# A change to a kernel

A Trainium2 kernel in Tile. Each change is traced through the code before it is run; then its result is given, and at the end why.

## The inputs

From the reference program:

~~~python
D_MODEL = 1024
BATCH = 1
SEQ = 512
DEPTH = 1
MIX_WIDTH = D_MODEL
MLSTM_WIDTH = MIX_WIDTH // 2
ATTN_WIDTH = MIX_WIDTH - MLSTM_WIDTH
MLSTM_HEADS = 4
MLSTM_HEAD_DIM = MLSTM_WIDTH // MLSTM_HEADS
MLSTM_QKV_BLOCK = 4
MLSTM_CONV = 5
MLSTM_CHUNK = 64
ATTN_HEAD_DIM = 64
ATTN_HEADS = ATTN_WIDTH // ATTN_HEAD_DIM
DILATED_PATTERNS = ((128, 1), (512, 4), (2048, 16))
ATTN_BLOCK = 64
REL_BUCKETS = 32
REL_MAX_DIST = 1024
N_EXPERTS = 16
EC_CAPACITY_FACTOR = 2
D_FF_EXPERT = 2 * D_MODEL
NORM_EPS = 1e-6
N_MOD = 6
PROJ_WIDTHS = (MLSTM_WIDTH, MLSTM_WIDTH, MLSTM_HEADS, MLSTM_HEADS, MLSTM_HEADS, MLSTM_HEADS,
               ATTN_WIDTH, ATTN_WIDTH, ATTN_WIDTH)
PROJ_TOTAL = sum(PROJ_WIDTHS)
DEPTH_2 = 2
N_META = 16
CHUNK = 128
PAD = (-N_META) % CHUNK
RET_HEADS = 4
RET_DK = 48
RET_DV = 96
RET_QK = RET_HEADS * RET_DK
RET_W = RET_HEADS * RET_DV
POOL_WINDOWS = (2, 4, 8, 16)
POOL_GROUP = 64
POOL_W = len(POOL_WINDOWS) * POOL_GROUP
FOX_HEADS = 6
FOX_DH = 64
def setup_inputs(seed=0):
    out = dict(first_inputs(seed))
    for name, value in second_inputs(seed + 1).items():
        if name != "x":
            out[name + "_2"] = value
    return out
def setup_inputs(seed=0):
    import zlib
    import numpy as np
    out = dict(_drawn_inputs(seed))
    spreads = {}
    factors = {'b_ada': 2.781,
     'norm1_g': 7.167,
     'conv_b': 5.921,
     'b_igate': 8.0,
     'mlstm_norm_g': 8.0,
     'mlstm_skip': 8.0,
     'q_norm_g': 8.0,
     'k_norm_g': 8.0,
     'rel_bias': 4.047,
     'norm2_g': 7.776,
     'b_router': 8.0,
     'ln_emb_g_2': 5.21,
     'ln_emb_b_2': 5.007,
     'ret_gn_g_2': 8.0,
     'ln1_g_2': 3.84,
     'ln1_b_2': 3.758,
     'ln2_g_2': 4.111,
     'ln2_b_2': 3.891}
    for name, (base, spread) in spreads.items():
        noise = np.random.default_rng([zlib.crc32(name.encode()), seed]).standard_normal(out[name].shape)
        drawn = base * np.exp(spread * noise) if base else spread * noise
        out[name] = jnp.asarray(drawn.astype(out[name].dtype))
    for name, factor in factors.items():
        out[name] = (out[name] * factor).astype(out[name].dtype)
    return out
~~~

## The kernel

This version passes the check below. Parts that the changes do not touch are left out, as marked.

~~~python
import math
from contextlib import ExitStack
import numpy as np
import concourse.bass as bass
import concourse.bacc as bacc
import concourse.tile as tile
from concourse import mybir
from concourse.bass_utils import run_bass_kernel_spmd
F32 = mybir.dt.float32
F32R = mybir.dt.float32r
AF = mybir.ActivationFunctionType
OP = mybir.AluOpType
AX = mybir.AxisListType
# ... lines 14 to 40 left out
class _Cols:
    def __init__(self):
        self.at, self.parts, self.n = {}, [], 0
    def add(self, name, arr):
        full = np.zeros((128, arr.shape[1]), np.float32)
        full[:arr.shape[0]] = arr
        self.at[name] = (self.n, arr.shape[1])
        self.parts.append(full)
        self.n += arr.shape[1]
    def done(self):
        return np.ascontiguousarray(np.concatenate(self.parts, axis=1))
MIX_ORDER = [0, 1, 2, 3, 4, 7, 5, 8, 6, 9, 12, 13, 14, 15, 10, 11]
GATE_ROWS = {"if": 0, "ib": 32, "ff": 64, "fb": 96}
def _bucket_consts():
# ... lines 55 to 62 left out
    mult = (n <= 64).astype(int) + ((n <= 256) & (n % 4 == 0)) + (n % 16 == 0)
    oh[32] = np.where(mult > 0, np.log(np.maximum(mult, 1)), NEG)
    return oh
def _host(inp):
    a = {k: np.asarray(v) for k, v in inp.items()}
    A = {}
# ... lines 69 to 78 left out
    xm, op, aq, ak, av = w[:, :512], w[:, 512:1024], w[:, 1040:1552], w[:, 1552:2064], w[:, 2064:2576]
# ... lines 80 to 83 left out
    blk = np.zeros((128, 12, 128), np.float32)
# ... lines 85 to 93 left out
        A[n] = np.ascontiguousarray(
            a[s][0].reshape(NE, 8, 128, 4, 512).transpose(0, 3, 2, 1, 4)).reshape(NE * 4, 128, 4096)
# ... lines 96 to 172 left out
    A["c_slot"] = np.concatenate([np.tile(np.arange(64.0), (128, 1)), (p % 64)[:, None]], axis=1).astype(np.float32)
# ... lines 174 to 194 left out
    return A, c.at
def _drain(g):
    for _ in g:
# ... lines 198 to 217 stand in the diff
        if w is not None:
            job.open += 1
            self.tails.append((self.now + w, job, g))
    def _tail(self, t):
        self.tails.remove(t)
        self.tail(t[2], t[1])
        self._close(t[1])
    def _close(self, job):
        job.open -= 1
        if job.open == 0:
            self.done.update(job.keys)
    def _one(self):
        idle = not (self.cur or self.jobs)
        for t in list(self.tails):
            if idle or t[0] <= self.now:
                self._tail(t)
                return 0.0
# ... lines 235 to 244 stand in the diff
            self._close(j)
            return 0.0
        if c is None:
            return None
        self.now += c
        return c
    def step(self, us):
        while us > 0 and self.left():
            c = self._one()
            if c is None:
                return
            us -= c
    def until(self, key, flush=False):
        while key not in self.done:
            if not self.left():
                raise RuntimeError(f"no job {key}")
            t = next((t for t in self.tails if key in t[1].keys), None) if flush and self.cur is None else None
# ... lines 262 to 285 left out
class _K:
    def __init__(self, nc, tc, A, at, out, dbg=None):
        self.nc, self.tc, self.A, self.at, self.out = nc, tc, A, at, out
        self.dbg = dbg or {}
        self.flip = 0
    def col(self, name, i=0, n=1, p=128):
        o = self.at[name][0]
        return self.cols[:p, o + i:o + i + n]
# ... lines 294 to 298 left out
    def split_w(self, w, n):
        nc = self.nc
        hi = self.spl.tile([128, 1024], F32R, name="whi", tag="whi", bufs=self.nspl)
        lo = self.spl.tile([128, 1024], F32R, name="wlo", tag="wlo", bufs=self.nspl)
        nc.scalar.activation(hi[:, :n], w, AF.Copy)
        nc.vector.tensor_sub(lo[:, :n], w, hi[:, :n].bitcast(F32))
        return hi, lo
# ... lines 306 to 310 left out
        nc, tc, A = self.nc, self.tc, self.A
# ... lines 312 to 326 left out
    def pool(self, name, **k):
        return self.tc.tile_pool(name=name, bufs=1, reuse_waits="tile", **k)
    def consts(self):
        nc, A = self.nc, self.A
        self.cols = self.cp.tile([128, A["cols"].shape[1]], F32, name="cols")
        nc.scalar.dma_start(self.cols, A["cols"])
        self.ident = self.cp.tile([128, 128], F32, name="ident")
# ... lines 334 to 340 left out
        self.mod = self.cp.tile([128, 48], F32, name="mod")
        self.zero32 = self.cp.tile([128, 1], F32, name="zero")
        nc.vector.memset(self.zero32, 0.0)
    def rsqrt(self, r, x, scale, eps, c=1.0, tmp=None):
        nc = self.nc
        t = self.wk("rs")[:r.shape[0], :r.shape[1]] if tmp is None else tmp
        eps, ev = eps
        nc.scalar.activation(t, x, AF.Ln, bias=eps, scale=scale)
        nc.scalar.activation(r, t, AF.Exp, scale=-0.5)
        nc.scalar.activation(t, r, AF.Square)
        nc.vector.scalar_tensor_tensor(t, x, ev / scale, t, op0=OP.add, op1=OP.mult)
        nc.vector.tensor_scalar(t, t, -0.5 * scale * c, 1.5 * c, op0=OP.mult, op1=OP.add)
        nc.vector.tensor_mul(r, r, t)
    def affine(self, i, scale, g):
        self.nc.vector.scalar_tensor_tensor(self.am[:, 8 * i:8 * i + 8], self.mod[:, scale:scale + 8], 1.0, g,
                                            op0=OP.add, op1=OP.mult)
    def first_mixer(self, ctx, mid, keep):
        nc, A, h = self.nc, self.A, self.h
        ident, ones, mod = self.ident, self.ones, self.mod
        xs = lambda k: h[:, k, 16:L2]
        pool = lambda n, c=ctx, **k: c.enter_context(self.pool(n, **k))
        rp = pool("rr", keep)
        rr = rp.tile([128, 512], F32, name="rr")
        self.slot = rp.tile([128, 65], F32, name="slot")
        wr = rp.tile([128, 8, 16], F32, name="wr")
        self.br = rp.tile([16, 1], F32, name="br")
        mix = self.h2 = pool("mix", mid).tile([128, 8, 512], F32, name="mix")
        am = self.am = self.cp.tile([128, 16], F32, name="am")
        self.rp, self.ringcols, self.rbufs = pool("rp1"), 2048, 4
# ... lines 370 to 372 left out
        sqp = pool("sq1")
        inner = ExitStack()
# ... lines 375 to 381 stand in the diff
        xn = [t8("xn0"), t8("xn1")]
        for j in range(2):
            nc.sync.dma_start(xn[j][:, :, :512], A["xT"][:, 4 * j:4 * j + 4])
        xnk = lambda k: xn[k // 4][:, k % 4, :512]
# ... lines 386 to 402 stand in the diff
                nc.scalar.activation(row, ps, AF.Copy)
                yield 2.0
                pc = sps()
                for q in range(4):
                    nc.tensor.transpose(pc[:, tsl[q]], row[:, tsl[q]], ident)
                m = mod[:, 4 * n:4 * n + 4]
                nc.vector.tensor_reduce(m, pc.rearrange("p (q j c) -> p q j c", q=4, j=4)[:, :, :, 0], AX.X, OP.add)
                nc.vector.tensor_add(m, m, self.col("b_ada", 4 * n, 4))
            def run(ws):
                ps = sps()
                for half in range(2):
                    for j in range(4):
                        nc.tensor.matmul(ps[32 * j:32 * j + 32], sc[:, 4 * half + j], ws[half][:, 512 * j:512 * j + 512],
# ... lines 416 to 424 stand in the diff
            sq = wk("sq")
            nc.scalar.activation(sq, xnk(k), AF.Square)
            nc.tensor.matmul(ss, ones, sq, start=(k == 0), stop=(k == 7))
            if k == 3:
                sg = p1.tile([128, 8], F32, name="sgc")
                nc.scalar.activation(sg, self.col("c", 0, 8), AF.Sigmoid)
                nc.vector.tensor_mul(sc[:, :, 0], sg, self.col("c", 0, 8))
        self.lnexp()
        r = wk("r")
        nc.scalar.activation(r, ss, AF.Ln, bias=self.eps6, scale=1.0 / D)
        nc.scalar.activation(r, r, AF.Exp, scale=-0.5)
        for k in range(8):
            nc.vector.tensor_mul(xnk(k), xnk(k), r)
        X = tuple(xp.tile([128, 8, 512], F32R, name="x" + p, tag="x" + p) for p in ("hi", "lo"))
        M = p1.tile([36, 512], F32, name="M")
        acol = p1.tile([128, 4, 36], F32, name="acol")
        gcol = p1.tile([128, 4, 36], F32, name="gcol")
        cache = {}
        def dense(m, ev, *a):
            def prep():
                c, j = divmod(m + 1, 2)
                if m == 0 or j == 0:
# ... lines 447 to 462 stand in the diff
                state.extend([pc, dps()])
                yield from self.mmh(state[1], slice(0, 512), [(pc, k, k, 128) for k in range(4)], X, part=0)
            def run2(_):
                pc, ps = state
# ... lines 467 to 474 stand in the diff
            nc.vector.tensor_scalar(G, ps[0:36], self.col("b_igate", p=36), None, op0=OP.add)
            nc.vector.tensor_scalar(f, ps[64:100], self.col("b_fgate", p=36), None, op0=OP.add)
            nc.vector.scalar_tensor_tensor(af, f, -1.0, f, op0=OP.mult, op1=OP.max)
            nc.scalar.activation(af, af, AF.Exp, scale=-1.0)
            nc.scalar.activation(af, af, AF.Ln, bias=1.0)
# ... lines 480 to 483 left out
            for r, st in ((slice(0, 4), 1), (slice(32, 36), -1)):
# ... lines 485 to 487 left out
                nc.vector.scalar_tensor_tensor(R2[64 + r.start:64 + r.stop], f[r], -1.0, M[r], op0=OP.mult, op1=OP.subtract)
            yield 14.0
            pt = sps()
            for t in range(4):
                nc.tensor.transpose(pt[:, 128 * t:128 * t + 100], R2[:, tsl[t]], ident[:100, :100])
# ... lines 493 to 505 stand in the diff
            nc.vector.tensor_scalar(cv, xm[:, i, 0:512], cw(0), self.col("conv_b", i), op0=OP.mult, op1=OP.add)
            for j in range(1, 5):
                nc.vector.scalar_tensor_tensor(cv, xm[:, i, j:j + 512], cw(j), cv, op0=OP.mult, op1=OP.add)
            nc.scalar.activation(sv, cv, AF.Sigmoid)
            nc.vector.tensor_mul(xc[:, i, :512], cv, sv)
            if i == 3:
                yield 1.0
                for t in range(4):
                    pv = sps()
                    for g in range(4):
                        nc.tensor.matmul(pv[:, tsl[g]], xm[:, g, 2 + 128 * t:130 + 128 * t], blk[:, 8 + g], start=True, stop=True)
                    nc.vector.tensor_copy(vtv[:, t, :, 0:128], pv.rearrange("p (g c) -> p g c", g=4))
                    yield 1.0
        def ev_o(ps, i):
# ... lines 520 to 526 stand in the diff
            dst = at[n]
            raw, sq = wk("raw"), wk("sq")
            nc.scalar.activation(sq, ps, AF.Square)
            nc.vector.tensor_scalar(raw, ps, self.col(n + "g"), None, op0=OP.mult)
            yield 1.2
            pn = sps()
            nc.tensor.matmul(pn, blk64, sq, start=True, stop=True)
# ... lines 534 to 537 left out
            nc.vector.tensor_mul(d[:, :, ::-1] if n == "q" else d, v3(raw), v3(sq))
        def values(c):
# ... lines 540 to 545 stand in the diff
                    at["v"] = t8("v")
                for t in range(4):
                    ps = dps()
                    for k in range(8):
                        a, b = pcs[k // 4]
                        o = slice(256 * (k % 4), 256 * (k % 4) + 256)
                        nc.tensor.matmul(ps[:, :256], X[0][:, k, tsl[t]], a[:, o], start=(k == 0), stop=False)
                        nc.tensor.matmul(ps[:, :256], X[0][:, k, tsl[t]], b[:, o], start=False, stop=False)
# ... lines 554 to 591 stand in the diff
                adas()
        for i in range(4):
            dense(9 + 2 * i, ev_qk, i, "q")
            dense(10 + 2 * i, ev_qk, i, "k")
# ... lines 596 to 599 left out
        for c in range(2):
            S.until(("ada", c), True)
            S.until(("ada", 2 + c), True)
            s = slice(4 * c, 4 * c + 4)
            nc.vector.scalar_tensor_tensor(am[:, s], mod[:, 8 + 4 * c:12 + 4 * c], 1.0, self.col("n1", 4 * c, 4), op0=OP.add, op1=OP.mult)
            for k in range(4 * c, 4 * c + 4):
                x = xnk(k)
                nc.scalar.activation(X[0][:, k], x, AF.Identity, scale=am[:, k:k + 1], bias=mod[:, k:k + 1])
                nc.vector.tensor_scalar(x, x, am[:, k:k + 1], mod[:, k:k + 1], op0=OP.mult, op1=OP.add)
                nc.vector.tensor_sub(X[1][:, k], x, X[0][:, k].bitcast(F32))
        ready = []
# ... lines 611 to 620 left out
        def rec_unit(g, t):
            q, k, hs, ms = qkh[g]
# ... lines 623 to 695 left out
        def att_unit(pr, t):
# ... lines 697 to 701 left out
            for hh in range(2):
                lg, mx = wk("lg"), pw.tile([128, 4], F32, name="mx", tag="mx", bufs=8)
# ... lines 704 to 749 left out
        wraw = []
        halves = [slice(0, 256), slice(256, 512)]
        def wout(m, rs):
            def run(pc):
                ps = dps()
                n = slice(rs[0].start, rs[-1].stop)
                yield from self.mmh(ps, n, [(pc, k, k, 128) for k in range(8)], Y, order)
                for r in rs:
                    x = xs(m)[:, r]
# ... lines 759 to 765 stand in the diff
            sq = small()
            nc.scalar.activation(sq, xs(m)[:, r], AF.Square)
            yield 1.5
            nc.tensor.matmul(ss2[r.start][:, :256], ones, sq, start=(m == 0), stop=(m == 7))
# ... lines 770 to 783 stand in the diff
                    active.remove(g)
            S.step(STEP1)
            if not S.left() and Y is None:
                Y = tuple(xp.tile([128, 8, 512], F32R, name="y" + p, tag="x" + p) for p in ("hi", "lo"))
                for c in range(4):
                    w = self.ring()
                    nc.sync.dma_start(w.rearrange("p (m c) -> p m c", m=2), A["wout"][2 * c:2 * c + 2].rearrange("m p c -> p m c"))
                    wraw.append(w)
                for m in range(2):
                    wout(m, halves)
                for r in halves:
                    for m in range(2, 8):
                        wout(m, [r])
                S.prep()
            if Y:
                while ready:
                    k = ready.pop(0)
                    self.split_x(Y[0][:, k], Y[1][:, k], mix[:, k])
                    order.append(k)
                    if len(order) == 8:
                        self.dump("mix", mix)
                        ss2, self.lg = {0: self.ops(), 256: sps()}, sps()
                        self.affine(1, 32, self.col("n2", 0, 8))
                        for j in range(4):
                            nc.scalar.dma_start(h[:, 2 * j:2 * j + 2, 16:], A["xT"][:, 2 * j:2 * j + 2])
        inner.close()
        self.open_experts(keep)
        S.finish()
        self.dump("x1T", h[:, :, 16:])
    def router(self, ctx):
        nc, A, h2, ident = self.nc, self.A, self.h2, self.ident
        self.dump("h2T", h2)
# ... lines 816 to 821 stand in the diff
        for t in range(4):
            nc.vector.tensor_scalar(lgT[:, tsl[t]], self.lg[:16, tsl[t]], self.br, None, op0=OP.add)
            nc.tensor.transpose(plv[:, t], lgT[:, tsl[t]], ident[:16, :16])
        af_ = p1.tile([128, 4, 16], F32, name="aff")
        m4 = p1.tile([128, 4], F32, name="m4")
        nc.vector.tensor_reduce(m4, plv, AX.X, OP.max)
        nc.vector.tensor_tensor(af_, plv, m4[:, :, None].to_broadcast([128, 4, 16]), op=OP.subtract)
        nc.scalar.activation(af_, af_, AF.Exp)
        nc.vector.tensor_reduce(m4, af_, AX.X, OP.add)
        nc.vector.reciprocal(m4, m4)
        nc.vector.tensor_mul(af_, af_, m4[:, :, None].to_broadcast([128, 4, 16]))
        pa = sps()
        for t in range(4):
            nc.tensor.transpose(pa[:16, 128 * t:128 * t + 128], af_[:, t], ident)
        self.aff = self.ep.tile([16, 512], F32, name="affT")
        self.posm = self.ep.tile([16, 512], F32, name="posm")
        wk = p1.tile([16, 512], F32, name="wk")
        nc.vector.tensor_copy(wk, pa[:16])
        nc.scalar.activation(self.aff, pa[:16], AF.Copy)
        tok = self.tok = self.ep.tile([128, 4, 1024], F32, name="tok")
        for t in range(4):
            for c in range(2):
                ps = sps()
# ... lines 845 to 850 stand in the diff
            nc.vector.match_replace(wk, m8, wk, -1.0)
        sel = p1.tile([16, 512], F32, name="sel")
        nc.vector.tensor_scalar(sel, wk, 0.0, None, op0=OP.is_lt)
        nc.vector.tensor_tensor_scan(wk, sel, self.zero32[:16].to_broadcast([16, 512]), 0.0, OP.add, OP.add)
        nc.vector.tensor_mul(wk, wk, sel)
        nc.vector.tensor_scalar(self.posm, wk, -1.0, None, op0=OP.add)
        self.dump("posm", self.posm)
        self.dump("aff", self.aff)
        pp = sps()
        for t in range(4):
            nc.tensor.transpose(pp[:, 16 * t:16 * t + 16], self.posm[:, 128 * t:128 * t + 128], ident[:16, :16])
        self.pos = self.ep.tile([128, 4, 16], F32, name="pos")
        nc.vector.tensor_copy(self.pos, pp[:, :64].rearrange("p (t e) -> p t e", t=4))
    def open_experts(self, keep):
        self.er = [keep.enter_context(self.pool("er", side="right"))]
    def experts(self, ctx):
        nc, tc, A = self.nc, self.tc, self.A
        h, ident = self.h, self.ident
        pw = ctx.enter_context(self.pool("ew"))
        pm = ctx.enter_context(self.pool("em", space=PSUM))
        def load(name, i):
            i_ = self.turn % 8 >= 5
            self.turn += 1
            w = self.er[i_].tile([128, 4096], F32, name="ew", tag="ew", bufs=3 if i_ else 5)
            nc.sync.dma_start(w, A[name][i])
            return w
# ... lines 877 to 884 left out
                ps = pm.tile([128, 4, 128], F32, name="sc", bufs=2)
# ... lines 886 to 895 left out
        def up(e, n):
# ... lines 897 to 903 left out
            gu = pw.tile([128, 512], F32, name="gus", bufs=2)
            nc.scalar.activation(gu, ps, AF.Copy)
            return gu
        def down(e, n, gu, py):
            wd = load("wd", 4 * e + n)
            pt = pm.tile([128, 4, 128], F32, name="gt", bufs=1)
            for j in range(4):
                nc.tensor.transpose(pt[:, j], gu[:, 128 * j:128 * j + 128], ident)
            sg = pw.tile([128, 4, 64], F32, name="sg", bufs=2)
            nc.scalar.activation(sg, pt[:, :, 0:64], AF.Silu)
            hd = pw.tile([128, 4, 64], F32, name="hd", bufs=2)
# ... lines 915 to 919 left out
                                     start=(n == 0 and j == 0), stop=(n == 3 and j == 3))
        ogs, ys = {}, {}
        def onehot(e):
            bc = lambda src: (ident[0:16, e:e + 1].to_broadcast([16, 128]), src)
            pa = pm.tile([128, 512], F32, name="bc", bufs=1)
            nc.tensor.matmul(pa, *bc(self.aff), start=True, stop=True)
            ab = pw.tile([128, 512], F32, name="ab", bufs=1)
            nc.scalar.activation(ab, pa, AF.Copy)
            pb = pm.tile([128, 512], F32, name="bc", bufs=1)
            nc.tensor.matmul(pb, *bc(self.posm), start=True, stop=True)
            og = ogs[e] = pw.tile([128, 512], F32, name="og", bufs=3)
            nc.vector.scalar_tensor_tensor(og, pb, self.slot[:, 64:65], ab, op0=OP.is_equal, op1=OP.mult)
        def scatter(es):
            for k in (0, 4, 1, 5, 2, 6, 3, 7):
                s = slice(64 * (k // 4), 64 * (k // 4) + 64)
                ps = pm.tile([128, 512], F32, name="sc", bufs=2)
                for i, e in enumerate(es):
                    nc.tensor.matmul(ps, ys[e][s, 128 * (k % 4):128 * (k % 4) + 128], ogs[e][s], start=(i == 0), stop=(i == len(es) - 1))
                nc.vector.scalar_tensor_tensor(h[:, k, 16:], ps, self.mod[:, 40 + k:41 + k], h[:, k, 16:], op0=OP.mult, op1=OP.add)
        def finish(e, py):
            y = ys[e] = pw.tile([128, 512], F32, name="y", bufs=3)
            nc.scalar.activation(y, py, AF.Copy)
            if e >= NE - 2:
                scatter([e])
            elif e % 2:
# ... lines 945 to 947 left out
        for e, n in [(e, n) for e in range(NE) for n in range(4)] + [(None, None)]:
            gu = up(e, n) if e is not None else None
            if prev is not None:
                pe, pn, pg = prev
                if pn == 0:
                    pys[pe] = pm.tile([128, 512], F32, name="py", bufs=2)
                down(pe, pn, pg, pys[pe])
# ... lines 955 to 962 left out
    def second(self, ctx):
        nc, tc, A = self.nc, self.tc, self.A
        pool = lambda n, **k: ctx.enter_context(self.pool(n, **k))
        self.wkw, self.nwk, self.nps = 544, 17, dict(d=2, s=4, o=2)
        self.rp, self.ringcols, self.rbufs = pool("rp3"), 2048, 3
# ... lines 968 to 971 left out
        nc.sync.dma_start(h[:, :, 0:16], A["metaT"])
        self.cst = {}
# ... lines 974 to 980 stand in the diff
                self.stat(k, r)
        X = self.xt("q", 8)
        ln = [self.norm("leg", "leb", r, X) for r in R]
        _drain(ln[0])
        ln = ln[1]
        for l in range(2):
            t0 = 16 if l else 0
            R = self.halves(t0)
            M = self.mixer(l, X, ln)
            for k in range(8):
                nc.gpsimd.tensor_add(h[:, k, t0:], X[0][:, k, t0:].bitcast(F32), X[1][:, k, t0:].bitcast(F32))
            Xn = self.xt("q", 8)
            self.wout(l, R[0], M)
            S.finish()
            ln = self.norm(f"ln1_g{l}", f"ln1_b{l}", R[0], Xn)
            self.wout(l, R[1], M)
            S.weave(ln, 2.7, 1.35)
            ln = self.norm(f"ln1_g{l}", f"ln1_b{l}", R[1], Xn)
            X = Xn
            X, ln = self.ffn(l, X, R, ln)
# ... lines 1001 to 1005 left out
    def ring(self):
        return self.rp.tile([128, self.ringcols], F32, name="ring", tag="ring", bufs=self.rbufs)
    def dps(self):
        return self.pm.tile([128, 512], F32, name="d", tag="d", bufs=self.nps["d"])
    def sps(self):
        return self.pm.tile([128, 512], F32, name="s", tag="s", bufs=self.nps["s"])
    def ops(self):
        return self.pm.tile([128, 512], F32, name="o", tag="o", bufs=self.nps["o"])
    def wk(self, name="wk"):
        return self.pw.tile([128, self.wkw], F32, name=name, tag="wk", bufs=self.nwk)
    def mmh(self, ps, r, ks, X, order=None, part=None):
# ... lines 1017 to 1049 left out
    def norm(self, g, b, r, X):
# ... lines 1051 to 1053 left out
        p1, p2 = self.sps()[:, :n], self.sps()[:, :n]
        nc.tensor.matmul(p1, self.ones, s1, start=True, stop=True)
        nc.tensor.matmul(p2, self.ones, s2, start=True, stop=True)
        mu, var = self.wk("mu")[:, :n], self.wk("var")[:, :n]
        nc.scalar.activation(mu, p1, AF.Copy, scale=1.0 / D)
        nc.scalar.activation(var, p1, AF.Square, scale=1.0 / D)
# ... lines 1060 to 1062 left out
        nc.scalar.activation(var, var, AF.Ln, bias=self.eps5)
        nc.scalar.activation(var, var, AF.Exp, scale=-0.5)
        yield
        for k in range(8):
# ... lines 1067 to 1070 left out
            gc, bc = self.col(g, k), self.col(b, k)
            if k % 2:
                nc.scalar.activation(x, t, AF.Identity, scale=gc, bias=bc)
            else:
                nc.vector.tensor_scalar(x, t, gc, bc, op0=OP.mult, op1=OP.add)
            if X is None:
                nc.sync.dma_start(self.out[:, k, r.start - 16:r.stop - 16], x)
            else:
                self.split_x(X[0][:, k, r], X[1][:, k, r], x)
            yield
    def wout(self, l, r, M):
        nc, A, S = self.nc, self.A, self.S
        order = [4, 5, 6, 7, 8, 0, 1, 2, 3]
        def job(m):
# ... lines 1085 to 1097 stand in the diff
        nc, A, cst, S = self.nc, self.A, self.cst, self.S
        ident, ones = self.ident, self.ones
        xp = self.xp
        R = self.halves(0)
        M = self.xt("p", 9)
        nt = [128, 128, 128, 128, 16]
# ... lines 1104 to 1119 stand in the diff
                        ps = self.dps()[:, :r.stop - r.start]
                        yield from self.mmh(ps, r, [(pcs[m], k, k, 128) for k in range(8)], X)
# ... lines 1122 to 1128 stand in the diff
        for i in range(2):
            nc.sync.dma_start(rope[i], A["c_rope"][:, i])
        cum = self.wk("cum")[32:64, :L2]
        def ev_ret(m, ps, r):
            if r.start == 0:
                qk[m] = xp.tile([128, L2], F32, name="rqk", tag="rqk", bufs=4)
            n = r.stop - r.start
            if m == 0:
                bf = self.at[f"bf{l}"][0]
                nc.vector.tensor_scalar(f[:, r], ps[32:64], self.cols[32:64, bf:bf + 1], None, op0=OP.add)
            x, t1 = self.wk("rx")[:, :n], self.wk("rt")[:, :n]
            nc.scalar.activation(x, ps, AF.Copy)
            pp = self.sps()[:, :n]
# ... lines 1142 to 1145 left out
            if m == 0 and r.start:
                af = self.wk("af")[32:64, :L2]
                nc.vector.scalar_tensor_tensor(af, f, -1.0, f, op0=OP.mult, op1=OP.max)
                nc.scalar.activation(af, af, AF.Exp, scale=-1.0)
                nc.scalar.activation(af, af, AF.Ln, bias=1.0)
                nc.vector.scalar_tensor_tensor(f, f, 0.0, af, op0=OP.min, op1=OP.subtract)
                nc.vector.tensor_tensor_scan(cum, f, self.zero32[32:64].to_broadcast([32, L2]), 0.0, OP.add, OP.add)
        VT = self.h.rearrange("p a b -> p (a b)")[:, :3840].rearrange("p (t c) -> p t c", t=5)
        def values(c):
# ... lines 1155 to 1160 stand in the diff
                    ps = self.dps()
                    n, ts = nt[t], tsl[t]
                    for k in range(8):
                        a, b = pcs[k // 4]
                        o = slice(256 * (k % 4), 256 * (k % 4) + 256)
                        nc.tensor.matmul(ps[:n, :256], X[0][:, k, ts], a[:, o], start=(k == 0), stop=False)
                        nc.tensor.matmul(ps[:n, :256], X[0][:, k, ts], b[:, o], start=False, stop=False)
                        nc.tensor.matmul(ps[:n, :256], X[1][:, k, ts], a[:, o], start=False, stop=(k == 7))
                        yield 0.32
                    nc.scalar.activation(VT[:n, t, 256 * c:256 * c + 256], ps[:n, :256], AF.Copy)
            S.add(("v", c), prep, run)
        graw = {}
        def ev_gate(m, ps, r):
            if r.start == 0:
                graw[m - 12] = self.wk("graw")[:96, :L2]
            nc.scalar.activation(graw[m - 12][:, r], ps[:96], AF.Copy)
        fqk = {}
        def ev_fox(m, ps, r):
            if r.start == 0:
                fqk[m] = xp.tile([128, L2], F32, name="fqk", tag="fqk", bufs=6)
# ... lines 1181 to 1308 left out
        def cbcast(sel, n):
            cb = self.wk("cb")[:n, :L2]
            for r in R:
                pc = self.sps()[:n, :r.stop - r.start]
# ... lines 1313 to 1316 left out
        def unit(pr, i):
            q, k = fqk[4 + pr], fqk[7 + pr]
            nk = 128 * (i + 1)
# ... lines 1320 to 1325 left out
            for hh in range(2):
                nc.tensor.matmul(ps[hh][:, tsl[i]], ident, cst["c_tri"], start=False, stop=True)
                lg, mx = self.wk("lg")[:, :nk], small()
# ... lines 1329 to 1357 left out
        def tail_unit(u):
# ... lines 1359 to 1361 left out
            p1, p2 = self.sps()[:n], self.sps()[:n]
            for hh in range(nh):
# ... lines 1364 to 1366 left out
                rr = slice(32 * hh, 32 * hh + 32)
# ... lines 1368 to 1370 left out
            lg, mx = self.wk("lg")[:n, :L2], small()[:n]
# ... lines 1372 to 1448 left out
        while active or S.left():
            for g in list(active):
                if next(g, 0) == 0:
                    active.remove(g)
            n += 1
            if n == 4:
                active.append(attention())
            if n == 14:
                active.append(pooling())
# ... lines 1458 to 1465 left out
    def ffn(self, l, X, R, ln):
        nc, A, S = self.nc, self.A, self.S
        parts = [(0, 8), (8, 15), (15, 22)]
        def up(f, f0, H, between):
# ... lines 1470 to 1475 stand in the diff
                    n = r.stop - r.start
                    pab = []
                    for j in range(2):
                        ps = (self.dps() if j else self.sps())[:, :n]
                        yield from self.mmh(ps, r, [(pcs[j], k, k, 128) for k in range(8)], X)
                        pab.append(ps)
                        if between:
                            between()
                    s = self.wk("fs")[:, :n]
                    nc.scalar.activation(s, pab[0], AF.Silu)
                    nc.vector.tensor_mul(s, s, pab[1])
                    self.split_x(H[0][:, f - f0, r], H[1][:, f - f0, r], s)
            S.add(("up", l, f), prep, run)
        def down(m, f0, f1, H, rs, pi):
            nk = f1 - f0
# ... lines 1491 to 1496 stand in the diff
                    ps = self.dps()[:, :r.stop - r.start]
                    yield from self.mmh(ps, r, [(pc, k, k, 128) for k in range(nk)], H)
# ... lines 1499 to 1505 stand in the diff
                done[0] = True
                _drain(ln)
        for pi, (f0, f1) in enumerate(parts):
            H = self.xt("p", 9)
            for f in range(f0, f1):
                up(f, f0, H, between)
            if pi < 2:
                for m in range(8):
                    down(m, f0, f1, H, R, pi)
            S.finish(keep=2 if pi < 2 else 0)
        Xn = self.xt("q", 8) if l == 0 else None
        for m in range(8):
            down(m, f0, f1, H, R[:1], 2)
        S.finish()
        ln = self.norm(f"ln2_g{l}", f"ln2_b{l}", R[0], Xn)
        for m in range(8):
            down(m, f0, f1, H, R[1:], 2)
        S.weave(ln, 2.1, 1.05)
        return Xn, self.norm(f"ln2_g{l}", f"ln2_b{l}", R[1], Xn)
def _build(nc, tc, A, at, out, dbg=None):
    _K(nc, tc, A, at, out, dbg).build()
def kernel(**inputs):
    arrays, at = _host(inputs)
    nc = bacc.Bacc("TRN2", target_bir_lowering=False, num_devices=1)
    A = {k: nc.dram_tensor(f"in_{k}", v.shape, mybir.dt.from_np(v.dtype), kind="ExternalInput").ap()
         for k, v in arrays.items()}
# ... lines 1532 to 1537 left out
~~~

## The check

Each version is built for the chip and then run in the instruction-level simulator with its race detector on. The run must end, and the outputs must be finite and agree with the reference within bounds. A version can fail by a data race, a semaphore race, a deadlock, NaN or inf, wrong values, a read of memory that it has not written, or a refusal by the build. The simulator fills memory that was never written with NaN and refuses most reads of bytes that still belong to an earlier tile. Tile gives a tile its slot at its first write; tiles of one tag take their slots in the order in which the code first writes them, while other ready work may be reordered; a deadlock over slots is found when the kernel is built.

## Change 1, to the kernel above

~~~diff
--- before.py
+++ after.py
@@ -198,20 +198,41 @@
         pass
 _END = object()
 class _Job:
-    def __init__(self, keys, prep, run):
-        self.keys, self.prep, self.run, self.ready, self.open = keys, prep, run, None, 1
+    def __init__(self, keys, prep, run, cost):
+        self.keys, self.run, self.cost, self.open = keys, run, cost, 1
+        self.g, self.state, self.ready = prep, 0, None
+    def load(self):
+        if self.state == 0:
+            self.state = 1
+            if self.g:
+                self.g = self.g()
+                next(self.g)
+    def prep(self):
+        self.load()
+        if self.state == 1:
+            self.state = 2
+            if self.g:
+                try:
+                    next(self.g)
+                except StopIteration as e:
+                    self.ready = e.value
 class _Stream:
-    def __init__(self, ahead):
-        self.ahead, self.jobs, self.cur, self.tails, self.now = ahead, [], None, [], 0.0
+    def __init__(self, deep, lead):
+        self.deep, self.lead, self.jobs, self.cur, self.tails, self.now = deep, lead, [], None, [], 0.0
         self.done = set()
-    def add(self, key, prep, run):
-        self.jobs.append(_Job(key if isinstance(key, list) else [key], prep, run))
+    def add(self, key, prep, run, cost=5.0):
+        self.jobs.append(_Job(key if isinstance(key, list) else [key], prep, run, cost))
     def left(self):
         return bool(self.cur or self.jobs or self.tails)
-    def prep(self, n=None):
-        for j in self.jobs[:self.ahead if n is None else n]:
-            if j.ready is None:
-                j.ready = (j.prep(),)
+    def prep(self):
+        for j in self.jobs[:self.deep]:
+            j.load()
+        c = 0.0
+        for j in self.jobs:
+            j.prep()
+            c += j.cost
+            if c >= self.lead:
+                break
     def tail(self, g, job=None):
         job = job or self.cur[0]
         w = next(g, None)
@@ -235,10 +256,10 @@
         if self.cur is None:
             if not self.jobs:
                 return 0.0
-            self.prep(1)
             j = self.jobs.pop(0)
-            self.cur = (j, j.run(j.ready[0]))
-            self.prep(self.ahead - 1)
+            j.prep()
+            self.cur = (j, j.run(j.ready))
+            self.prep()
         c = next(self.cur[1], _END)
         if c is _END:
             j, self.cur = self.cur[0], None
@@ -375,7 +396,7 @@
         p1 = pool("p1", inner)
         self.pw, self.wkw, self.nwk = pool("pw1", inner), 512, 15
         pw = self.pw
-        S = self.S = _Stream(2)
+        S = self.S = _Stream(4, 4.0)
         wk, sps, dps = self.wk, self.sps, self.dps
         t8 = lambda name: p1.tile([128, 4, 520], F32, name=name, tag="t8", bufs=3)
         tsl = [slice(128 * t, 128 * t + 128) for t in range(4)]
@@ -386,17 +407,20 @@
         blk = p1.tile([128, 12, 128], F32, name="blk")
         trif = p1.tile([128, 2, 128], F32, name="trif")
         blk64 = p1.tile([128, 128], F32, name="blk64")
-        sc = p1.tile([128, 8, 32], F32, name="sc")
+        sc = self.sc = rp.tile([128, 8, 32], F32, name="sc")
         nc.vector.memset(sc, 0.0)
-        def ada(n, spare=False):
+        def ada(n):
             def prep():
-                if spare:
+                if n == 2:
                     w = mix.rearrange("p a b -> p (a b)")
                     ws = [w[:, :2048], w[:, 2048:]]
+                elif n == 3:
+                    ws = [t8("stage").rearrange("p a b -> p (a b)")[:, :2048], self.ring()]
                 else:
                     ws = [self.ring() for _ in range(2)]
                 for half, w in enumerate(ws):
                     nc.sync.dma_start(w, A["wada"][n, :, 2048 * half:2048 * half + 2048])
+                yield
                 return ws
             def rest(ps):
                 row = wk("adarow")
@@ -416,9 +440,9 @@
                                          start=(half == 0), stop=(half == 1))
                     yield 0.9
                 S.tail(rest(ps))
-            S.add(("ada", n), prep, run)
+            S.add(("ada", n), prep, run, 2.0)
         ada(0)
-        ada(2, True)
+        ada(2)
         S.prep()
         ss = self.ops()
         for k in range(8):
@@ -447,16 +471,18 @@
                     w = cache[c] = self.ring()
                     if m == 0:
                         nc.sync.dma_start(w[:, 1024:], A["win"][0])
-                        for x, n in ((blk, "blk"), (trif, "c_trif"), (blk64, "c_blk64"), (self.slot, "c_slot"), (wr, "wr"), (self.br, "br")):
-                            nc.scalar.dma_start(x, A[n])
                     else:
                         nc.sync.dma_start(w.rearrange("p (m c) -> p m c", m=2), A["win"][m:m + 2].rearrange("m p c -> p m c"))
+                if m == 1:
+                    for x, n in ((blk, "blk"), (trif, "c_trif"), (blk64, "c_blk64"), (self.slot, "c_slot"), (wr, "wr"), (self.br, "br")):
+                        nc.sync.dma_start(x, A[n])
+                yield
                 return self.split_w(cache[c][:, 1024 * j:1024 * j + 1024], 1024)
             def run(pc):
                 ps = dps()
                 yield from self.mmh(ps, slice(0, 512), [(pc, k, k, 128) for k in range(8)], X)
                 S.tail(ev(ps, *a))
-            if m > 1:
+            if m:
                 S.add(("in", m), prep, run)
                 return
             def run1(pc):
@@ -467,8 +493,8 @@
                 yield from self.mmh(ps, slice(0, 512), [(pc, k, k, 128) for k in range(4, 8)], X, part=1)
                 S.tail(ev(ps, *a))
             state = []
-            S.add(("in1", m), prep, run1)
-            late.append(lambda: S.add(("in", m), lambda: None, run2))
+            S.add(("in1", m), prep, run1, 2.6)
+            late.append(lambda: S.add(("in", m), None, run2, 2.6))
         late = []
         def ev_gates(ps):
             G, f, af, lf, R2 = wk("G")[:36], wk("f")[:36], wk("af")[:36], wk("lf")[:36], wk("R2")[:100]
@@ -493,13 +519,17 @@
             ptv = pt.rearrange("p (t c) -> p t c", t=4)
             nc.vector.tensor_copy(acol, ptv[:, :, 0:36])
             nc.vector.tensor_copy(gcol, ptv[:, :, 64:100])
-        xm, xc, vt = t8("xm"), h[:, 4:8], h[:, 0:4]
+        at = {}
+        xc, vt = h[:, 4:8], h[:, 0:4]
         vflat = vt.rearrange("p a b -> p (a b)")[:, :2064]
-        nc.gpsimd.memset(xm[:, :, 0:2], 0.0)
-        nc.gpsimd.memset(xm[:, :, 514:516], 0.0)
         nc.gpsimd.memset(vflat.rearrange("p (g c) -> p g c", c=129)[:, :, 128:129], 1.0)
         vtv = vflat.rearrange("p (t g c) -> p t g c", t=4, g=4)
         def ev_xm(ps, i):
+            if i == 0:
+                at["xm"] = t8("xm")
+                nc.gpsimd.memset(at["xm"][:, :, 0:2], 0.0)
+                nc.gpsimd.memset(at["xm"][:, :, 514:516], 0.0)
+            xm = at["xm"]
             nc.scalar.activation(xm[:, i, 2:514], ps, AF.Copy)
             cv, sv = wk("cv"), wk("sv")
             cw = lambda j: self.col("conv_w", 5 * i + j)
@@ -520,7 +550,6 @@
             nc.scalar.activation(mix[:, i], ps, AF.Sigmoid)
             return
             yield
-        at = {}
         def ev_qk(ps, i, n):
             if n not in at:
                 at[n] = t8(n)
@@ -540,6 +569,7 @@
             def prep():
                 w = self.ring()
                 nc.sync.dma_start(w, A["winv"][c])
+                yield
                 return [self.split_w(w[:, 1024 * j:1024 * j + 1024], 1024) for j in range(2)]
             def run(pcs):
                 if "v" not in at:
@@ -554,38 +584,42 @@
                         nc.tensor.matmul(ps[:, :256], X[1][:, k, tsl[t]], a[:, o], start=False, stop=(k == 7))
                         yield 0.32
                     nc.scalar.activation(at["v"][:, t, 256 * c:256 * c + 256], ps[:, :256], AF.Copy)
-            S.add(("v", c), prep, run)
-        rest = list(range(4, 12))
+            S.add(("v", c), prep, run, 20.0)
+        rest = list(range(4, 10))
         def adas(n=1):
             for _ in range(n):
                 if rest:
                     ada(rest.pop(0))
         bd = self.dr.tile([8, 1024], F32, name="bd")
-        def relative(_):
+        def buckets():
             relb = p1.tile([33, 8], F32, name="relb")
-            nc.scalar.dma_start(relb, A["relb"])
+            nc.sync.dma_start(relb, A["relb"])
+            bkt = [wk("bkt") for _ in range(2)]
+            for j in range(2):
+                nc.sync.dma_start(bkt[j][:33], A["c_bucket"][:, 512 * j:512 * j + 512])
+            yield
+            return relb, bkt
+        def relative(args):
+            relb, bkt = args
             for j in range(2):
                 o = slice(512 * j, 512 * j + 512)
-                bkt = wk("bkt")
-                nc.scalar.dma_start(bkt[:33], A["c_bucket"][:, o])
                 ps = sps()
-                nc.tensor.matmul(ps[:8], relb, bkt[:33], start=True, stop=True)
+                nc.tensor.matmul(ps[:8], relb, bkt[j][:33], start=True, stop=True)
                 beta = wk("beta")
                 nc.vector.tensor_copy(beta[:8], ps[:8])
                 nc.scalar.dma_start(bd[:, o], beta[:8])
                 yield 0.5
             strip(0)
         dense(0, ev_gates)
-        dense(1, ev_xm, 0)
         ada(1)
-        ada(3, True)
+        ada(3)
         for f in late:
             f()
-        for i in range(1, 4):
+        for i in range(4):
             dense(1 + i, ev_xm, i)
             if i == 1:
                 adas()
-        S.add("rel", lambda: None, relative)
+        S.add("rel", buckets, relative, 1.0)
         for i in range(4):
             dense(5 + i, ev_o, i)
             if i % 2:
@@ -759,7 +793,10 @@
                     nc.vector.scalar_tensor_tensor(x, ps[:, r.start - n.start:r.stop - n.start], mod[:, 16 + m:17 + m], x,
                                                    op0=OP.mult, op1=OP.add)
                     S.tail(square(m, r))
-            S.add(("out", m), lambda: self.split_w(wraw[m // 2][:, 1024 * (m % 2):1024 * (m % 2) + 1024], 1024), run)
+            def prep():
+                yield
+                return self.split_w(wraw[m // 2][:, 1024 * (m % 2):1024 * (m % 2) + 1024], 1024)
+            S.add(("out", m), prep, run, 2.6 * len(rs))
         def small():
             return sqp.tile([128, 256], F32, name="sq2", tag="sq2", bufs=2)
         def square(m, r):
@@ -770,14 +807,21 @@
             if m == 7:
                 self.rsqrt(rr[:, r], ss2[r.start][:, :256], 1.0 / D, (self.eps6, 1e-6), tmp=small())
                 h2 = mix
+                def logits(j):
+                    nc.tensor.matmul(self.lg[:16, r], wr[:, j], h2[:, j, r], start=(j == 0), stop=(j == 7))
                 for k in range(8):
                     t = small()
                     nc.vector.tensor_mul(t, xs(k)[:, r], rr[:, r])
-                    nc.scalar.activation(h2[:, k, r], t, AF.Identity, scale=am[:, 8 + k:9 + k], bias=mod[:, 24 + k:25 + k])
-                    if k % 4 == 3:
-                        yield 3.5
-                        for j in range(k - 3, k + 1):
-                            nc.tensor.matmul(self.lg[:16, r], wr[:, j], h2[:, j, r], start=(j == 0), stop=(j == 7))
+                    if k % 2:
+                        nc.vector.tensor_scalar(h2[:, k, r], t, am[:, 8 + k:9 + k], mod[:, 24 + k:25 + k], op0=OP.mult, op1=OP.add)
+                    else:
+                        nc.scalar.activation(h2[:, k, r], t, AF.Identity, scale=am[:, 8 + k:9 + k], bias=mod[:, 24 + k:25 + k])
+                    if k > 1:
+                        yield 0.7
+                        logits(k - 2)
+                for k in (6, 7):
+                    yield 0.7
+                    logits(k)
         while active or (S.left() and Y is None):
             for g in list(active):
                 if next(g, 0) == 0:
@@ -816,6 +860,21 @@
         p1 = ctx.enter_context(self.pool("q1"))
         sps = self.sps
         tsl = [slice(128 * t, 128 * t + 128) for t in range(4)]
+        def ada(n):
+            w = p1.tile([128, 4096], F32, name="wada", tag="wada", bufs=1)
+            nc.sync.dma_start(w, A["wada"][n])
+            ps = sps()
+            for k in range(8):
+                j = k % 4
+                nc.tensor.matmul(ps[32 * j:32 * j + 32], self.sc[:, k], w[:, 512 * k:512 * k + 512], start=(k < 4), stop=(k >= 4))
+            row = p1.tile([128, 512], F32, name="row", tag="row", bufs=1)
+            nc.scalar.activation(row, ps, AF.Copy)
+            pc = sps()
+            for q in range(4):
+                nc.tensor.transpose(pc[:, tsl[q]], row[:, tsl[q]], ident)
+            m = self.mod[:, 4 * n:4 * n + 4]
+            nc.vector.tensor_reduce(m, pc.rearrange("p (q j c) -> p q j c", q=4, j=4)[:, :, :, 0], AX.X, OP.add)
+            nc.vector.tensor_add(m, m, self.col("b_ada", 4 * n, 4))
         lgT = p1.tile([16, 512], F32, name="lgT")
         pl = sps()
         plv = pl[:, :64].rearrange("p (t e) -> p t e", t=4)
@@ -845,6 +904,8 @@
                 for k in range(4):
                     nc.tensor.transpose(ps[:, 128 * k:128 * k + 128], h2[:, 4 * c + k, 128 * t:128 * t + 128], ident)
                 nc.scalar.activation(tok[:, t, 512 * c:512 * c + 512], ps, AF.Copy)
+        for n in (10, 11):
+            ada(n)
         m8 = p1.tile([16, 8], F32, name="m8")
         for r in range(8):
             nc.vector.max(m8, wk)
@@ -974,7 +1035,7 @@
         for n in ("c_perm", "c_tri", "c_gam", "c_ttri", "c_tsel", "c_icnt", "poolw"):
             self.cst[n] = self.xp.tile(list(A[n].shape), F32, name=n)
             nc.scalar.dma_start(self.cst[n], A[n])
-        S = self.S = _Stream(2)
+        S = self.S = _Stream(3, 2.0)
         R = self.halves(0)
         for r in R:
             for k in range(8):
@@ -1085,13 +1146,14 @@
             def prep():
                 w = self.ring()
                 nc.sync.dma_start(w[:, :1152], A["wout2"][l, m])
+                yield
                 return [self.split_w(w[:, :1024], 1024), self.split_w(w[:, 1024:1152], 128)]
             def run(pcs):
                 ps = self.dps()[:, :r.stop - r.start]
                 yield from self.mmh(ps, r, [(pcs[k // 8], k % 8, k, 96 if k < 4 else 128) for k in order], M)
                 self.resid(m, r, ps, ALPHA)
                 self.stat(m, r)
-            S.add(("wout", l, r.start, m), prep, run)
+            S.add(("wout", l, r.start, m), prep, run, 2.9)
         for m in range(8):
             job(m)
     def mixer(self, l, X, ln):
@@ -1104,16 +1166,15 @@
         tsl = [slice(128 * i, 128 * i + n) for i, n in enumerate(nt)]
         cache = {}
         S.done.clear()
-        def weights(m):
-            c, j = divmod(MIX_ORDER.index(m), 2)
-            if c not in cache:
-                w = self.ring()
-                nc.sync.dma_start(w.rearrange("p (m c) -> p m c", m=2), A["win2"][l, 2 * c:2 * c + 2].rearrange("m p c -> p m c"))
-                cache[c] = w
-            return self.split_w(cache[c][:, 1024 * j:1024 * j + 1024], 1024)
         def dense(ms, ev, between=None):
             def prep():
-                return {m: weights(m) for m in ms}
+                pos = [divmod(MIX_ORDER.index(m), 2) for m in ms]
+                for c, _ in pos:
+                    if c not in cache:
+                        w = cache[c] = self.ring()
+                        nc.sync.dma_start(w.rearrange("p (m c) -> p m c", m=2), A["win2"][l, 2 * c:2 * c + 2].rearrange("m p c -> p m c"))
+                yield
+                return {m: self.split_w(cache[c][:, 1024 * j:1024 * j + 1024], 1024) for m, (c, j) in zip(ms, pos)}
             def run(pcs):
                 for r in R:
                     for m in ms:
@@ -1122,7 +1183,7 @@
                         ev(m, ps, r)
                         if between:
                             between(m, r)
-            S.add(ms, prep, run)
+            S.add(ms, prep, run, 5.4 * len(ms))
         qk = {}
         f = self.wk("f")[32:64, :L2]
         rope = [self.wk("rope")[:, :L2] for _ in range(2)]
@@ -1155,6 +1216,7 @@
             def prep():
                 w = self.ring()
                 nc.sync.dma_start(w, A["winv2"][l, c])
+                yield
                 return [self.split_w(w[:, 1024 * j:1024 * j + 1024], 1024) for j in range(2)]
             def run(pcs):
                 for t in range(5):
@@ -1470,6 +1532,7 @@
             def prep():
                 w = self.ring()
                 nc.sync.dma_start(w.rearrange("p (m c) -> p m c", m=2), A["w13"][l, f].rearrange("m p c -> p m c"))
+                yield
                 return [self.split_w(w[:, 1024 * j:1024 * j + 1024], 1024) for j in range(2)]
             def run(pcs):
                 for r in R:
@@ -1491,6 +1554,7 @@
             def prep():
                 w = self.ring()
                 nc.sync.dma_start(w[:, :128 * nk], A["w2"][l, m, :, 128 * f0:128 * f1])
+                yield
                 return self.split_w(w[:, :128 * nk], 128 * nk)
             def run(pc):
                 for r in rs:
@@ -1499,7 +1563,7 @@
                     self.resid(m, r, ps, None if pi else ALPHA)
                     if pi == len(parts) - 1:
                         self.stat(m, r)
-            S.add(("down", l, pi, rs[0].start, m), prep, run)
+            S.add(("down", l, pi, rs[0].start, m), prep, run, 0.3 * nk * len(rs))
         done = [False]
         def between():
             if not done[0]:
~~~

### Trace

1. Hunks in order.
- `_Job`/`_Stream`: prep becomes a generator; `load()` runs up to the `yield` (DMAs), `prep()` runs the rest (`split_w`). `deep` jobs are loaded ahead, jobs are prepared until cost reaches `lead`.
- `_one`: pops, calls `j.prep()`, then `self.prep()`.
- First mixer: `_Stream(4, 4.0)`; tag `ring` has `rbufs` 4, tag `t8` has `bufs=3`.
- `sc` moves to pool `rr` (`keep`), 1 KiB per partition.
- `ada`: n=2 stages in `mix`, n=3 in a new `t8("stage")` plus a ring tile.
- `dense`: constant DMAs move to m=1 on the sync queue; only m=0 is split into two parts.
- `xm` is allocated inside `ev_xm` at i=0; `at` moves up.
- `rest` becomes 4..9; `buckets` loads `relb` and two `wk("bkt")` tiles early.
- `wout`, `square`: generator prep; logits delayed by two k; odd k on VectorE.
- `router`: new `ada(10)`, `ada(11)` with tags `wada` (16 KiB), `row`, PSUM tag `s`.
- Second part: `_Stream(3, 2.0)` with `rbufs` 3; yields and costs.

2. Generator protocol. Every printed prep has one `yield`, then a `return`, caught as `e.value`. `run2` has `prep=None`, so `ready` stays None, and it ignores its argument. One `dense` prep closure serves one job only: `in1` for m=0, `in` otherwise.

3. Queue order: ada0, ada2, in1_0, ada1, ada3, in0, in1, in2, ada4, in3, in4, rel, in5. Ring tiles by load:
- `S.prep()` with only ada0 and ada2 queued: R1, R2 (ada0); ada2 writes `mix`.
- Pop ada0: loads in1_0 (R3), ada1 (R4, R5). R5 needs a fourth slot back: R1. `self.cur = (j, j.run(j.ready))` only creates the generator, so ada0's matmuls are traced after R5's DMA. R1's readers need `sc` and R1's own DMA, both earlier, so the sync queue waits and then continues.
- The same pop loads ada3: `stage`, R6 (needs R2, same readers). Costs 2.0 + 2.6 ≥ 4, so in1_0 is split from R3.
- Pop in1_0: loads in1 (R7, needs R3, already split).
- Pop ada1: in2 shares R7 (c=1, j=1). Pop ada3: ada4 takes R8, R9, needing R4, R5, read by ada1, which depends on nothing later.
- Pop in0: in3 takes R10, needing R6 (ada3's matmuls). Pop in2: rel. Pop ada4: in5 takes R11; R7 was split for in2 before.
Each wait points at readers that need only earlier sync DMAs. No cycle forms here.

4. Tag `t8`, three slots: xn0, xn1, stage. Does `xm` find a slot? It is first written in `ev_xm` at i=0, the tail of in1. `stage` is read by ada3 only; xn0 and xn1 are last read by `tensor_sub(X[1][:, k], x, ...)`, which in1's matmuls need anyway. So `xm`, q and k get three slots. `v` needs one of those three released, by `ev_xm` i=3 finishing with `xm`, which comes earlier in the queue. `stage` flattens to 2080 columns; 2048 are written and 2048 read.

5. Does ada2's staging in `mix` collide? ada3 no longer uses it, and `ev_o` writes `mix[:, i]` after ada2's reads on one tile, so the dependency is tracked.

6. `X` timing. `S.until(("ada", c), True)` for c=0 runs ada0 and ada2, then X[0:4] is written. For c=1 it runs in1_0 (k 0..3), ada1, ada3, then X[4:8]. in0 uses k 4..7 and comes after ada3. With the flush, ada3's tail could be taken once `cur` is None; the body of `until` is partly left out. The order ada1, ada3, late is kept, and in1 (all k) sits behind in0.

7. Constants. `blk`, `trif`, `blk64`, `slot`, `wr`, `br` load when in1 is loaded (pop of in1_0). First reads are `ev_xm` i=3, `ev_qk` and later units. All follow. Engine SP, plain fp32 copies: legal.

8. `buckets`. Two `bkt` tiles of tag `wk` (15 slots) are written at the pop of in2 and held until rel runs, four jobs later. Can the sync queue block on a `wk` slot whose holder needs a later sync DMA? Holders then are `ev_gates` (G, f, af, lf, R2), `ev_xm` (cv, sv), `adarow`, `r`: well under 15, each released by compute on data loaded earlier. `bkt[j][:33]` is written and the same rows are read.

9. Which mod columns come from ada10 and ada11? `mod[:, 40:48]`. The first mixer reads 0..15, `16 + m`, `24 + k`, and `affine(1, 32, ...)` reads 32..39 (ada 8, 9, still in `rest`). Columns 40..47 are read in `scatter`, inside `experts`, after `router`. The remaining `adas()` calls are partly left out; the passing code placed eight, and six are needed.

10. Router `ada` matmuls. k=0..3 write quadrants 0..3 with `start`, k=4..7 accumulate on the same quadrants. The Trainium skill, PSUM — Partial Sum Buffer, states that a first matmul clears bits only in the quadrants it writes, so the four groups are independent. Column check: old half h, slice j is wada column 2048h + 512j with `sc[:, 4h + j]`; new is 512k with `sc[:, k]`, k = 4h + j. They match. All 128 partitions of `ps` are written before `row` reads it. `sc` lives in `rr` on `keep`, so it outlives `inner.close()`. `wada` with `bufs=1`: the second DMA waits for ada10's matmuls, which need only the first DMA. PSUM tag `s`: `lg`, `pl`, `pa` are released by their reads before these tiles. Space: `q1` grows by 16 KiB + 2 KiB while `er` (5 × 16 KiB), `tok` (16 KiB), `mix` (16 KiB) and `h` (about 17 KiB) are live; the sizes of the other open pools are left out, so no total can be formed.

11. Logits. Trips k=2..7 issue j=0..5, then j=6, 7; each `h2[:, j, r]` is written first. Can the two halves' groups interleave in bank `lg`, so that the second `start` clears the first group's bits? Half one's tail takes about 1.5 + 8 × 0.7 ≈ 7; half two reaches m=7 only after six more jobs of cost 2.6. The old tail took 1.5 + 7. The groups stay apart. `tensor_scalar` with two fp32 pointer scalars on partitions 0..127 is legal.

12. Second part, three ring slots, `deep` 3. At a pop the current job is already split, so its ring tile's readers are traced; three loads then fit three slots. `lead` 2.0 prepares one job ahead for costs 5.0, 2.9 and 0.3 × 7 × 1 = 2.1, so `whi`/`wlo` demand does not exceed the old two-job depth. In the first mixer in0 (2.6) lets in1 be split as well, with one other pair live at most; `nspl` is left out. A multi-tile `dense(ms)` could want more than three ring tiles; its calls are left out, and the readers would still need only earlier DMAs.

13. Weighing. No printed line shows a certain fault. Possible ones, in order: SBUF space for `wada` in `q1`, and a slot deadlock from loads traced before their slot's readers. The riskiest new access is R5's DMA waiting on ada0; it closes because ada0's `nc.tensor.matmul(... ws[half] ...)` depends only on earlier loads and `sc`. The version is expected to pass.

Verdict before the run: it passes the check (chance of passing: 62 in 100).

### Result

The version was refused by the build.

~~~text
ValueError: Not enough space for pool "q1" with 24.3125 kb per partition, max_allocated=0 in MemoryType.SB. There was 21.125 kb per partition left
  Pool allocated at kernel.py:860
  line 1598, in kernel: _build(nc, tc, A, at, out)
  line 1590, in _build: _K(nc, tc, A, at, out, dbg).build()
  line 333, in build: with ExitStack() as ctx:
~~~

## Trying a fix

The message says that "q1" needs 24.3125 kb per partition where 21.125 kb were left. The printed tiles account for this: `wada` 16, `row`, `lgT`, `wk` and `sel` 2 each, `aff` 0.25, and `m4` and `m8` 32 bytes each. The new `ada` adds 18 of them; without it the pool needs 6.3125. Steps 10 and 13 raised this space but formed no total. A repair must save at least 3.1875 kb. `wada` is the place: each matmul reads only 512 of its 4096 columns. Pieces of 1024 columns in three slots take 12 kb and keep both projections in `router`, with loads still ahead of use.

~~~diff
--- before.py
+++ after.py
@@ -862,10 +862,11 @@
         tsl = [slice(128 * t, 128 * t + 128) for t in range(4)]
         def ada(n):
-            w = p1.tile([128, 4096], F32, name="wada", tag="wada", bufs=1)
-            nc.sync.dma_start(w, A["wada"][n])
             ps = sps()
             for k in range(8):
-                j = k % 4
-                nc.tensor.matmul(ps[32 * j:32 * j + 32], self.sc[:, k], w[:, 512 * k:512 * k + 512], start=(k < 4), stop=(k >= 4))
+                j, o = k % 4, 512 * (k % 2)
+                if o == 0:
+                    w = p1.tile([128, 1024], F32, name="wada", tag="wada", bufs=3)
+                    nc.sync.dma_start(w, A["wada"][n, :, 512 * k:512 * k + 1024])
+                nc.tensor.matmul(ps[32 * j:32 * j + 32], self.sc[:, k], w[:, o:o + 512], start=(k < 4), stop=(k >= 4))
             row = p1.tile([128, 512], F32, name="row", tag="row", bufs=1)
             nc.scalar.activation(row, ps, AF.Copy)
~~~

The pool falls to 20.3125 kb, 0.8125 below what was left. Each piece holds the columns of k and k + 1, so the products are unchanged. A fourth piece waits for the first piece's two matmuls, traced before it and fed by earlier loads, so no cycle forms. The refusal may have hidden another: `sc` in `rr` takes 1 kb more while `experts` opens its pools, whose total is not printed. The new job order is also still unrun. Chance of passing: 70 in 100.

The patched version passed the check.

The run confirms that `q1` fits with `wada` in three 1024-column slots, and the pools opened later in the build fit too; the patched version was not run on a chip. The patch cures the fault for the check. It keeps both projections in `router` and gives up loading each in one DMA: four smaller loads replace it. By the printed tiles, 0.8125 kb stay free at `q1`. No other printed place needs mending.

## Why change 1 failed

The rule comes from the message: the pool asks for the sum of its tags, each times its `bufs`, and that sum must fit in what the open pools leave. A tile on 16 partitions still costs its row of bytes, so `lgT`, `wk` and `sel` count in full. Before the change `router` staged no weights in this pool, and its small tiles fitted. The 1 KiB of `sc` in `rr` likely narrowed the remainder further.

On a chip. The build refuses this version, so no program exists and nothing reaches a chip.

The trace in hindsight. Step 10 reached the place and stopped at "no total can be formed". Step 13 ranked this space first among the possible faults, yet called R5's DMA the riskiest access and forecast a pass. The missing total was a reason for doubt, and a lower bound was open: `er` as counted (80 KiB), `tok`, `mix` and `h` (about 49), `rr` (about 4), `aff` and `posm` (4) and the new `q1` give about 161 KiB before `cols`, other constants and other pools. `load` also indexes a second expert pool of three slots, 48 KiB; the printed `open_experts` opens only the first, so whether the second is open in `router` cannot be read. With it the sum is about 209 KiB, and the Trainium skill, SBUF — State Buffer, gives about 208 KiB usable per partition. The second suspicion of step 13, the slot deadlock, was no fault: the patched version keeps the early ring loads of step 3 and passes.

To carry over. When a change adds tiles to a pool, or keeps a tile in a pool that stays open longer, add the printed tiles of the open pools, each tag times its `bufs`, as a lower bound against the usable SBUF per partition. Where pools are left out, the sum is only a lower bound: the nearer it comes to the limit, the less a fit can be assumed. A staging tile of which each reader takes only a part can be staged in smaller pieces.
